# A change to a kernel

A Trainium2 kernel in Tile for eight cores. Each change is traced through the code before it is run; then its result is given, and at the end why.

## The inputs

From the reference program:

~~~python
D_MODEL = 1024
BATCH = 1
SEQ = 1024
DEPTH = 1
GRID_W = 64
CTX_LEN = 256
SSD_HEADS = 16
SSD_HEAD_DIM = 64
SSD_INNER = SSD_HEADS * SSD_HEAD_DIM
SSD_GROUPS = 2
SSD_STATE = 128
SSD_CONV = 5
SSD_CHUNK = 128
SSD_XBC = SSD_INNER + 2 * SSD_GROUPS * SSD_STATE
SSD_COLS = SSD_XBC + 2 * SSD_HEADS
FFT_GROUPS = 4
FFT_GROUP_DIM = 128
FFT_WIDTH = FFT_GROUPS * FFT_GROUP_DIM
GMLP_GROUPS = 4
GMLP_GROUP_DIM = 128
GMLP_WIDTH = GMLP_GROUPS * GMLP_GROUP_DIM
GMLP_CHUNK = 128
N_BRANCH = 3
D_FF = 2816
FFN_CONV = 3
EPS = 1e-6
OFF_DT = SSD_XBC
OFF_Z = SSD_COLS
OFF_FFT = OFF_Z + SSD_INNER
OFF_GMLP = OFF_FFT + FFT_WIDTH
OFF_GATE = OFF_GMLP + 2 * GMLP_WIDTH
IN_COLS = OFF_GATE + N_BRANCH * D_MODEL
IN_SPLIT = (OFF_DT, OFF_Z, OFF_FFT, OFF_GMLP, OFF_GATE)
kernel_name = "hybrid_ssd_fnet_gmlp_convffn_dit"
_first_inputs = setup_float32
_narrow_inputs = setup_float32
~~~

The reference program's inputs, by name, type and shape, before any split over the cores:

~~~text
x: bfloat16 [1, 1024, 1024]
c: bfloat16 [1, 1024]
ctx: bfloat16 [1, 256, 1024]
c_ctx: bfloat16 [1024]
w_mod: bfloat16 [1, 1024, 6144]
b_mod: bfloat16 [1, 6144]
norm1_w: bfloat16 [1, 1024]
w_in: bfloat16 [1, 1024, 7200]
ssd_conv_w: bfloat16 [1, 5, 1536]
ssd_conv_b: bfloat16 [1, 1536]
ssd_a_log: bfloat16 [1, 2, 16]
ssd_dt_bias: bfloat16 [1, 2, 16]
ssd_d: bfloat16 [1, 16]
ssd_norm_w: bfloat16 [1, 1024]
gmlp_w_s: bfloat16 [1, 4, 128, 128]
gmlp_b_s: bfloat16 [1, 4, 128]
w_ssd_o: bfloat16 [1, 1024, 1024]
w_fft_o: bfloat16 [1, 512, 1024]
w_gmlp_o: bfloat16 [1, 512, 1024]
w_out: bfloat16 [1, 1024, 1024]
norm2_w: bfloat16 [1, 1024]
ffn_w_up: bfloat16 [1, 1024, 5632]
ffn_conv_w: bfloat16 [1, 3, 5632]
ffn_conv_b: bfloat16 [1, 5632]
ffn_w_down: bfloat16 [1, 2816, 1024]
final_norm_w: bfloat16 [1024]
~~~

## The kernel

This version passes the check below.

~~~python
import math
import numpy as np
import ml_dtypes
from concourse import mybir
import concourse.bass as bass
AF = mybir.ActivationFunctionType
OP = mybir.AluOpType
BF = mybir.dt.bfloat16
F32 = mybir.dt.float32
EPS = 1e-6
RG = [list(range(8))]
def input_shard_spec():
    return {}
def _consts():
    i = np.arange(128)
    k, q = i[:, None], i[None, :]
    ident = (k == q)
    cst = np.concatenate([ident, k <= q, k >= q, np.ones((128, 128)), k > q, k < q], axis=1)
    ang = 2 * np.pi * np.outer(i, i) / 128.0
    s = 1.0 / math.sqrt(128.0)
    dft = np.stack([np.concatenate([np.cos(ang[:, 64 * h:64 * h + 64]), np.sin(ang[:, 64 * h:64 * h + 64])], axis=1)
                    for h in (0, 1, 0, 1, 0, 1, 0, 1)]) * s
    l = np.arange(512).reshape(4, 128)
    kk = np.arange(512)
    seq = np.zeros((128, 4, 2, 2, 512), np.float64)
    for par in range(2):
        a = 2 * np.pi * ((l[:, :, None] * (2 * kk + par)[None, None, :]) % 1024) / 1024.0
        seq[:, :, par, 0, :] = np.cos(a).transpose(1, 0, 2) / 32.0
        seq[:, :, par, 1, :] = -np.sin(a).transpose(1, 0, 2) / 32.0
    b = ml_dtypes.bfloat16
    return cst.astype(np.float32).astype(b), dft.astype(b), seq.reshape(128, 8192).astype(b)
def kernel(tc, ins, outs):
    nc = tc.nc
    V, A, G, T, SY = nc.vector, nc.scalar, nc.gpsimd, nc.tensor, nc.sync
    DEP = mybir.DependencyInfo(mybir.DependencyClass.Sync, mybir.DependencyReason.DATA)
    def gate(load, after):
        if after is not None:
            tc.add_manual_dep(load.ins, after.ins.name, DEP, reason="pace")
        return load
    cst_np, dft_np, seq_np = _consts()
    cst_d = nc.inline_tensor(cst_np, name="cst_tab")
    dft_d = nc.inline_tensor(dft_np, name="dft_tab")
    seq_d = nc.inline_tensor(seq_np, name="seq_tab")
    pid = SY.partition_id()
    pida = A.partition_id()
    def mm(out, lhsT, rhs, start, stop):
        return T.matmul(out, lhsT, rhs, start=start, stop=stop)
    with tc.sbuf_pool(name="P", bufs=1) as P, tc.psum_pool(name="PS", bufs=1) as PP:
        def ps(shape, dt=F32):
            return PP.tile(shape, dt, tag="ps", name="ps", bufs=5)
        def pj(shape, dt=F32):
            return PP.tile(shape, dt, tag="pj", name="pj", bufs=3)
        w_in = ins["w_in"][0].rearrange("(k p) c -> p k c", p=128)
        cst = P.tile([128, 6, 128], BF, name="cst")
        x_own = P.tile([128, 1024], BF, name="x_own")
        grecv = P.tile([128, 8, 384], BF, name="grecv")
        fgrecv = [P.tile([128, 8, 64], BF, name="fgrecv%d" % h) for h in range(2)]
        yrecv = P.tile([128, 8, 130], BF, name="yrecv")
        prmA = P.tile([128, 56], F32, name="prmA")
        prm = P.tile([128, 40], F32, name="prm")
        fcp = P.tile([128, 4, 44], F32, name="fcp")
        ab = P.tile([128, 2, 512], F32, name="ab")
        A2 = P.tile([128, 8], F32, name="A2")
        SH2 = P.tile([128, 8], F32, name="SH2")
        g12b = P.tile([128, 2, 1024], BF, name="g12b")
        fnwb = P.tile([128, 1024], BF, name="fnwb")
        ident = cst[:, 0, :]
        mh = P.tile([128, 2], F32, name="mh")
        V.memset(mh[:], -0.5)
        def rsq(ap):
            G.tensor_tensor(ap, ap, mh[:ap.shape[0], 0:ap.shape[1]], OP.pow)
        WA = P.tile([128, 8, 1024], BF, tag="WA", name="wssd")
        WB = P.tile([128, 8, 1024], BF, tag="WB", name="wfg")
        WC = P.tile([128, 8, 1024], BF, tag="WC", name="wout")
        hlT = P.tile([128, 8, 1280], BF, tag="K20b", name="hlT")
        xq = [P.tile([128, 4, 1024], BF, tag="K20a%d" % h, name="xq%d" % h) for h in range(2)]
        xq.append(P.tile([128, 2, 1024], BF, tag="K10", name="xq2"))
        wmod1 = P.tile([128, 8, 256], BF, tag="K4", name="wmod1")
        w_tok = P.tile([128, 8, 768], BF, tag="K12b", name="w_tok")
        S_ctx = tc.sbuf_pool(name="S", bufs=1)
        S = S_ctx.__enter__()
        pre = S.tile([128, 1], F32, name="pre")
        A.activation(pre[:], mh[:, 0:1], AF.Silu)
        grp = pid // 4
        g4 = pid // 2
        offs = [pid * 128, 1024 + grp * 128, 1280 + grp * 128]
        cv = S.tile([128, 2, 8], BF, name="cv")
        A.dma_start(out=cv[:, 0, :], in_=ins["c"][0].rearrange("(p k) -> p k", p=128))
        A.dma_start(out=cv[:, 1, :], in_=ins["c_ctx"].rearrange("(p k) -> p k", p=128))
        cstr = cst_d[:, :].rearrange("p (a b) -> p a b", a=6)
        A.dma_start(out=cst[:, 0, :], in_=cstr[:, 0, :])
        prowA = S.tile([56, 128], BF, name="prowA")
        A.dma_start(out=prowA[0:8, :], in_=ins["norm1_w"][0].rearrange("(a b) -> a b", b=128))
        A.dma_start(out=prowA[8:56, :], in_=ins["b_mod"][0].rearrange("(a b) -> a b", b=128))
        wm = ins["w_mod"][0].rearrange("(p k) c -> p k c", p=128)
        xv = ins["x"][0].rearrange("(q c p) f -> q p c f", q=2, p=128)
        SY.dma_start(out=xq[0][:, 0:2, :], in_=xv[0, :, 0:2, :])
        SY.dma_start(out=xq[0][:, 2:4, :], in_=xv[0, :, 2:4, :])
        SY.dma_start(out=wmod1[:], in_=wm[:, :, bass.ds(pid * 256, 256)])
        SY.dma_start(out=xq[1][:, 0:2, :], in_=xv[1, :, 0:2, :])
        SY.dma_start(out=xq[1][:, 2:4, :], in_=xv[1, :, 2:4, :])
        sc = S.tile([128, 8, 2], BF, name="silc")
        A.activation(sc[:].rearrange("p k v -> p v k"), cv[:], AF.Silu)
        sm1i = S.tile([128, 4], F32, name="sm1i")
        sm1 = S.tile([128, 16, 2], F32, name="sm1")
        pm = ps([128, 4])
        for t in range(2):
            for k in range(8):
                mm(pm[:, 2 * t:2 * t + 2], wmod1[:, k, t * 128:(t + 1) * 128], sc[:, k, :], k == 0, k == 7)
        first = V.tensor_copy(sm1i[:], pm[:])
        gate(SY.dma_start(out=xq[2][:], in_=ins["ctx"][0].rearrange("(c p) f -> p c f", p=128)), first)
        w_dt = S.tile([128, 8, 2, 2], BF, name="w_dt")
        for d in range(2):
            SY.dma_start(out=w_dt[:, :, d, :], in_=w_in[:, :, bass.ds(1536 + 16 * d + pid * 2, 2)])
        w_xbc = P.tile([128, 8, 3, 128], BF, tag="wx", name="w_xbc")
        for j in (2, 0, 1):
            SY.dma_start(out=w_xbc[:, :, j, :], in_=w_in[:, :, bass.ds(offs[j], 128)])
        prow = S.tile([40, 128], BF, name="prow")
        SY.dma_start(out=prow[0:8, :], in_=ins["norm2_w"][0].rearrange("(a b) -> a b", b=128))
        SY.dma_start(out=prow[8:16, :], in_=ins["ssd_norm_w"][0].rearrange("(a b) -> a b", b=128))
        cw = ins["ssd_conv_w"][0]
        cbv = ins["ssd_conv_b"]
        for j in (2, 0, 1):
            SY.dma_start(out=prow[16 + 5 * j:21 + 5 * j, :], in_=cw[:, bass.ds(offs[j], 128)])
            SY.dma_start(out=prow[31 + j:32 + j, :], in_=cbv[:, bass.ds(offs[j], 128)])
        SY.dma_start(out=prow[34:35, :], in_=ins["gmlp_b_s"][0][bass.ds(g4, 1), :])
        hc = S.tile([128, 10], BF, name="hc")
        SY.dma_start(out=hc[:, 0:4].rearrange("p (a b) -> p a b", a=2),
                     in_=ins["ssd_dt_bias"][0][:, bass.ds(pid * 2, 2)].partition_broadcast(128))
        SY.dma_start(out=hc[:, 4:8].rearrange("p (a b) -> p a b", a=2),
                     in_=ins["ssd_a_log"][0][:, bass.ds(pid * 2, 2)].partition_broadcast(128))
        SY.dma_start(out=hc[:, 8:10], in_=ins["ssd_d"][0][bass.ds(pid * 2, 2)].partition_broadcast(128))
        SY.dma_start(out=cst[:, 1:6, :], in_=cstr[:, 1:6, :])
        w_f = S.tile([128, 8, 128], BF, name="w_f")
        SY.dma_start(out=w_f[:], in_=w_in[:, :, bass.ds(2592 + g4 * 128, 128)])
        dftc = S.tile([128, 128], BF, name="dftc")
        SY.dma_start(out=dftc[:], in_=dft_d[bass.ds(pid, 1), :, :].rearrange("a p c -> (a p) c"))
        SY.dma_start(out=w_tok[:, :, 0:128], in_=w_in[:, :, bass.ds(1568 + pid * 128, 128)])
        SY.dma_start(out=w_tok[:, :, 128:192], in_=w_in[:, :, bass.ds(3104 + pid * 64, 64)])
        SY.dma_start(out=w_tok[:, :, 192:256], in_=w_in[:, :, bass.ds(3616 + pid * 64, 64)])
        SY.dma_start(out=w_tok[:, :, 384:768], in_=w_in[:, :, bass.ds(4128 + pid * 384, 384)])
        with tc.collective(replica_groups=RG, shared_outs=[sm1[:]], sems=1) as cc:
            inc = cc.remote_dma_broadcast_einops(sm1[:].rearrange("p (r t) v -> p r (t v)", r=8), sm1i[:],
                                                 remote_sem=cc.sems[0], repeat="R p f -> S p R f")
            cc.wait_inc(cc.sems[0], inc, acquire=[sm1[:]])
        ptp = pj([128, 56], BF)
        T.transpose(ptp[:], prowA[:], ident[:56, :56])
        V.tensor_copy(prmA[:], ptp[:])
        NW1, BM = 0, 8
        mod1 = S.tile([128, 16, 2], F32, name="mod1")
        A1 = S.tile([128, 8, 2], F32, name="A1")
        with tc.high_priority():
            V.tensor_tensor(mod1[:], sm1[:], prmA[:, BM:BM + 16].unsqueeze(2).to_broadcast([128, 16, 2]), OP.add)
            V.scalar_tensor_tensor(A1[:], mod1[:, 8:16, :], 1.0,
                                   prmA[:, NW1:NW1 + 8].unsqueeze(2).to_broadcast([128, 8, 2]), OP.add, OP.mult)
        ss = S.tile([128, 10], F32, name="ss")
        dgr = S.tile([128, 10, 128], BF, tag="dg", name="dgr")
        def stats(p2):
            for c in (2 * p2, 2 * p2 + 1):
                xc = xq[c // 4][:, c % 4, :]
                if c not in (1, 3, 5):
                    sq = S.tile([128, 1024], BF, tag="sq", name="sq")
                    A.activation(sq[:], xc, AF.Square, accum_out=ss[:, c:c + 1])
                else:
                    sq = S.tile([128, 1024], BF, tag="sqd", name="sqd")
                    V.tensor_tensor_reduce(sq[:], xc, xc, 1.0, 0.0, OP.mult, OP.add, ss[:, c:c + 1])
            sp = ss[:, 2 * p2:2 * p2 + 2]
            V.tensor_scalar(sp, sp, 1.0 / 1024, EPS, OP.mult, OP.add)
            rsq(sp)
            for c in (2 * p2, 2 * p2 + 1):
                V.tensor_scalar(dgr[:, c, :], ident, ss[:, c:c + 1], None, OP.mult)
        for q in range(2):
            stats(2 * q)
            stats(2 * q + 1)
            banks = [(pj if k % 8 in (1, 3, 5) else ps)([128, 4, 128]) for k in range(8)]
            for c in range(4):
                for k in range(8):
                    mm(banks[k][:, c, :], xq[q][:, c, k * 128:(k + 1) * 128], dgr[:, 4 * q + c, :], True, True)
            for k in range(8):
                o = hlT[:, k, q * 512:(q + 1) * 512].rearrange("p (c t) -> p c t", c=4)
                if k % 2 == 0:
                    A.activation(o, banks[k][:], AF.Identity, bias=mod1[:, k, 0:1], scale=A1[:, k, 0:1])
                else:
                    V.tensor_scalar(o, banks[k][:], A1[:, k, 0:1], mod1[:, k, 0:1], OP.mult, OP.add)
        stats(4)
        for k2 in range(4):
            bank = (ps, pj)[k2 % 2]([128, 2, 2, 128])
            for q in range(2):
                for c in range(2):
                    k = 2 * k2 + q
                    mm(bank[:, q, c, :], xq[2][:, c, k * 128:(k + 1) * 128], dgr[:, 8 + c, :], True, True)
            for q in range(2):
                k = 2 * k2 + q
                o = hlT[:, k, 1024:1280].rearrange("p (c t) -> p c t", c=2)
                if k2 % 2 == 0:
                    last_ev = A.activation(o, bank[:, q], AF.Identity, bias=mod1[:, k, 1:2], scale=A1[:, k, 1:2])
                else:
                    V.tensor_scalar(o, bank[:, q], A1[:, k, 1:2], mod1[:, k, 1:2], OP.mult, OP.add)
        ptp2 = ps([128, 40], BF)
        T.transpose(ptp2[:, 0:35], prow[0:35, :], ident[:35, :35])
        V.tensor_copy(prm[:, 0:35], ptp2[:, 0:35])
        NW2, SNW, CW, CB, BS = 0, 8, 16, 31, 34
        dg = S.tile([128, 2, 5, 128], BF, tag="dg", name="dg")
        for j in range(2):
            for t in range(5):
                V.tensor_scalar(dg[:, j, t, :], ident, prm[:, CW + 5 * j + t:CW + 5 * j + t + 1], None, OP.mult)
        wmod2 = P.tile([128, 8, 512], BF, tag="K10", name="wmod2")
        SY.dma_start(out=x_own[:], in_=ins["x"][0][bass.ds(pid * 128, 128), :])
        gate(SY.dma_start(out=wmod2[:], in_=wm[:, :, bass.ds(2048 + pid * 512, 512)]), None)
        seqA = [P.tile([128, 2, 2, 2, 512], BF, tag="K20a%d" % h, name="seq%d" % h) for h in range(2)]
        for h in range(2):
            SY.dma_start(out=seqA[h][:], in_=seq_d[:, 4096 * h:4096 * h + 4096].rearrange(
                "p (c a b k) -> p c a b k", c=2, a=2, b=2))
        wsr = S.tile([128, 128], BF, name="wsr")
        gate(SY.dma_start(out=wsr[:], in_=ins["gmlp_w_s"][0][bass.ds(g4, 1), :, :].rearrange("a q s -> (a q) s")), None)
        frow = [S.tile([88, 128], BF, name="frow%d" % i) for i in range(2)]
        fw = ins["ffn_conv_w"][0].rearrange("j (a b) -> j a b", b=128)
        for j in range(3):
            gate(SY.dma_start(out=frow[j // 2][44 * (j % 2):44 * (j % 2) + 44, :], in_=fw[j]), None)
        gate(SY.dma_start(out=frow[1][44:88, :], in_=ins["ffn_conv_b"][0].rearrange("(a b) -> a b", b=128)), None)
        gate(SY.dma_start(out=fnwb[:], in_=ins["final_norm_w"][:].partition_broadcast(128)), None)
        for h in range(2):
            gate(SY.dma_start(out=WB[:, 4 * h:4 * h + 4, :], in_=ins[("w_fft_o", "w_gmlp_o")[h]][0].rearrange("(k p) c -> p k c", p=128)), None)
        for h in range(2):
            gate(SY.dma_start(out=WA[:, 4 * h:4 * h + 4, :], in_=ins["w_ssd_o"][0].rearrange("(k p) c -> p k c", p=128)[:, 4 * h:4 * h + 4, :]), None)
        for h in range(2):
            gate(SY.dma_start(out=WC[:, 4 * h:4 * h + 4, :], in_=ins["w_out"][0].rearrange("(k p) c -> p k c", p=128)[:, 4 * h:4 * h + 4, :]), None)
        cT = [S.tile([128, 1284], BF, name="cT%d" % j) for j in range(3)]
        def off(c):
            return c * 128 if c < 8 else 1028 + (c - 8) * 128
        for j in (2, 0, 1):
            raw = S.tile([128, 1288], BF, tag="raw", name="raw", bufs=2)
            V.memset(raw[:, 0:2], 0.0)
            V.memset(raw[:, 1026:1030], 0.0)
            V.memset(raw[:, 1286:1288], 0.0)
            for n3, (t0, n, o) in enumerate(((0, 512, 2), (512, 512, 514), (1024, 256, 1030))):
                pr = pj([128, 512])
                for k in range(8):
                    mm(pr[:, :n], w_xbc[:, k, j, :], hlT[:, k, t0:t0 + n], k == 0, k == 7)
                if n3 == 0:
                    V.tensor_copy(raw[:, o:o + n], pr[:, :n])
                else:
                    A.copy(raw[:, o:o + n], pr[:, :n])
            if j == 2:
                pdt = ps([128, 10, 4])
                for c in range(10):
                    for k in range(8):
                        mm(pdt[:, c, :], hlT[:, k, c * 128:(c + 1) * 128], w_dt[:, k, :, :].rearrange("p a b -> p (a b)"), k == 0, k == 7)
            cb = prm[:, CB + j:CB + j + 1]
            if j == 2:
                acc = S.tile([128, 1284], F32, tag="acc", name="acc")
                V.tensor_scalar(acc[:], raw[:, 0:1284], prm[:, CW + 5 * j:CW + 5 * j + 1], cb, OP.mult, OP.add)
                for t in range(1, 5):
                    V.scalar_tensor_tensor(acc[:], raw[:, t:t + 1284], prm[:, CW + 5 * j + t:CW + 5 * j + t + 1], acc[:],
                                           OP.mult, OP.add)
                A.activation(cT[j][:], acc[:], AF.Silu)
            else:
                for (t0, n) in ((0, 512), (512, 512), (1028, 256)):
                    pc = ps([128, 512])
                    for t in range(5):
                        mm(pc[:, :n], dg[:, j, t, :], raw[:, t0 + t:t0 + t + n], t == 0, t == 4)
                    A.activation(cT[j][:, t0:t0 + n], pc[:, :n], AF.Silu, bias=cb)
        xT, BT, CT = cT
        w_fT = S.tile([128, 8, 128], BF, tag="w_fT", name="w_fT")
        pf = pj([128, 8, 128], BF)
        for k in range(8):
            T.transpose(pf[:, k, :], w_f[:, k, :], ident)
        A.copy(w_fT[:], pf[:])
        for h in range(2):
            pw = pj([128, 4, 128])
            for k in range(4):
                mm(pw[:, k, :], w_fT[:, 4 * h + k, :], dftc[:], True, True)
            A.copy(w_tok[:, 4 * h:4 * h + 4, 256:384], pw[:])
        hcf = S.tile([128, 10], F32, name="hcf")
        V.tensor_copy(hcf[:], hc[:])
        eal = S.tile([128, 4], F32, name="eal")
        gate(A.activation(eal[:], hcf[:, 4:8], AF.Exp), last_ev)
        dtv = S.tile([128, 10, 4], F32, name="dtv")
        V.tensor_tensor(dtv[:], pdt[:], hcf[:, 0:4].unsqueeze(1).to_broadcast([128, 10, 4]), OP.add)
        dte = S.tile([128, 10, 4], F32, name="dte")
        A.activation(dte[:], dtv[:], AF.Abs)
        A.activation(dte[:], dte[:], AF.Exp, scale=-1.0)
        A.activation(dte[:], dte[:], AF.Ln, bias=1.0)
        dt = S.tile([128, 10, 4], F32, name="dt")
        V.scalar_tensor_tensor(dt[:], dtv[:], 0.0, dte[:], OP.max, OP.add)
        la = S.tile([128, 10, 4], F32, name="la")
        V.scalar_tensor_tensor(la[:], dt[:], -1.0, eal[:].unsqueeze(1).to_broadcast([128, 10, 4]), OP.mult, OP.mult)
        lhl = S.tile([128, 2, 40], BF, name="lhl")
        laf = la[:].rearrange("p c j -> p (c j)")
        V.tensor_copy(lhl[:, 0, :], laf)
        V.tensor_tensor(lhl[:, 1, :], laf, lhl[:, 0, :], OP.subtract)
        pcum = ps([128, 5, 40])
        for kd in range(5):
            for b in range(2):
                mm(pcum[:, kd, :], cst[:, kd + 1, :], lhl[:, b, :], b == 0, b == 1)
        E = S.tile([128, 5, 10, 4], F32, name="E")
        A.activation(E[:].rearrange("p a c j -> p a (c j)"), pcum[:], AF.Exp)
        Ein = S.tile([128, 8, 4], F32, name="Ein")
        V.tensor_copy(Ein[:, :, 0:2], E[:, 0, 0:8, 0:2])
        V.tensor_copy(Ein[:, :, 2:4], E[:, 1, 0:8, 2:4])
        idD = S.tile([128, 2, 128], BF, name="idD")
        for h in range(2):
            V.tensor_scalar(idD[:, h, :], ident, hcf[:, 8 + h:9 + h], None, OP.mult)
        sm2i = S.tile([128, 8], F32, name="sm2i")
        sm2 = S.tile([128, 32, 2], F32, name="sm2")
        pm2 = pj([128, 8])
        for t in range(4):
            for k in range(8):
                mm(pm2[:, 2 * t:2 * t + 2], wmod2[:, k, t * 128:(t + 1) * 128], sc[:, k, :], k == 0, k == 7)
        V.tensor_copy(sm2i[:], pm2[:])
        with tc.collective(replica_groups=RG, shared_outs=[sm2[:]], sems=1) as cc:
            inc = cc.remote_dma_broadcast_einops(sm2[:].rearrange("p (r t) v -> p r (t v)", r=8), sm2i[:],
                                                 remote_sem=cc.sems[0], repeat="R p f -> S p R f")
            cc.wait_inc(cc.sems[0], inc, acquire=[sm2[:]])
        x_tok = S.tile([128, 10, 128], BF, tag="raw", bufs=2, name="x_tok")
        B_tok = S.tile([128, 10, 128], BF, tag="raw", bufs=2, name="B_tok")
        for src, dst in ((xT, x_tok), (BT, B_tok)):
            for (c0, n) in ((0, 8), (8, 2)):
                pt = ps([128, 8, 128], BF)
                for c in range(n):
                    T.transpose(pt[:, c, :], src[:, off(c0 + c):off(c0 + c) + 128], ident)
                V.tensor_copy(dst[:, c0:c0 + n, :], pt[:, 0:n, :])
        xdt = P.tile([128, 8, 4, 64], BF, tag="K10", name="xdt")
        xw = S.tile([128, 10, 4, 64], BF, name="xw")
        wE = S.tile([128, 10, 4], F32, name="wE")
        for d in range(2):
            V.tensor_tensor(wE[:, :, 2 * d:2 * d + 2], E[:, 3 + d, :, 2 * d:2 * d + 2], dt[:, :, 2 * d:2 * d + 2], OP.mult)
        xt4 = x_tok[:].rearrange("p c (h e) -> p c h e", h=2)
        for d in range(2):
            V.tensor_tensor(xw[:, :, 2 * d:2 * d + 2, :], xt4,
                            wE[:, :, 2 * d:2 * d + 2].unsqueeze(3).to_broadcast([128, 10, 2, 64]), OP.mult)
        for d in range(2):
            G.tensor_tensor(xdt[:, :, 2 * d:2 * d + 2, :], xt4[:, 0:8],
                            dt[:, 0:8, 2 * d:2 * d + 2].unsqueeze(3).to_broadcast([128, 8, 2, 64]), OP.mult)
        st = S.tile([128, 10, 4, 64], BF, tag="acc", name="st")
        for c2 in range(5):
            pst = ps([128, 2, 256])
            for q in range(2):
                c = 2 * c2 + q
                mm(pst[:, q, :], B_tok[:, c, :], xw[:, c, :, :].rearrange("p a e -> p (a e)"), True, True)
            A.copy(st[:, 2 * c2:2 * c2 + 2, :, :].rearrange("p c a e -> p c (a e)"), pst[:])
        prev = P.tile([128, 8, 4, 64], BF, tag="K4", name="prev")
        for d, eng, order in ((0, V, [8, 9] + list(range(8))), (1, G, [9, 8] + list(range(7, -1, -1)))):
            cur = None
            for n, c in enumerate(order):
                if c < 8:
                    A.copy(prev[:, c, 2 * d:2 * d + 2, :], cur[:])
                if n == 9:
                    break
                nxt = S.tile([128, 2, 64], F32, tag="S%d" % d, name="Sst", bufs=2)
                if n == 0:
                    eng.tensor_copy(nxt[:], st[:, c, 2 * d:2 * d + 2, :])
                elif d == 0:
                    for h in range(2):
                        eng.scalar_tensor_tensor(nxt[:, h, :], cur[:, h, :], E[:, 2, c, 2 * d + h:2 * d + h + 1],
                                                 st[:, c, 2 * d + h, :], OP.mult, OP.add)
                else:
                    eng.tensor_tensor(nxt[:], cur[:], E[:, 2, c, 2 * d:2 * d + 2].unsqueeze(2).to_broadcast([128, 2, 64]), OP.mult)
                    eng.tensor_tensor(nxt[:], nxt[:], st[:, c, 2 * d:2 * d + 2, :], OP.add)
                cur = nxt
        sz = S.tile([128, 8, 128], BF, name="sz")
        uv = S.tile([128, 8, 128], BF, tag="sqd", name="uv")
        Pt = S.tile([128, 8, 128], BF, tag="sq", name="Pt")
        tokmm = []
        for c in range(8):
            pa = pj([128, 384])
            for k in range(8):
                i = mm(pa[:], hlT[:, k, c * 128:(c + 1) * 128], w_tok[:, k, 0:384], k == 0, k == 7)
            tokmm.append(i)
            tz = S.tile([128, 2, 128], F32, tag="tz", name="tz", bufs=2)
            x2 = S.tile([128, 128], F32, tag="x2", name="x2", bufs=2)
            A.copy(Pt[:, c, :], pa[:, 256:384])
            A.activation(tz[:, 0, :], pa[:, 0:128], AF.Tanh, scale=0.5)
            A.activation(x2[:], pa[:, 128:256], AF.Square, scale=math.sqrt(0.044715))
            V.scalar_tensor_tensor(x2[:], x2[:], 1.0, pa[:, 128:256], OP.add, OP.mult)
            A.activation(tz[:, 1, :], x2[:], AF.Tanh, scale=math.sqrt(2 / math.pi))
            V.scalar_tensor_tensor(sz[:, c, :], tz[:, 0, :], 1.0, pa[:, 0:128], OP.add, OP.mult)
            V.scalar_tensor_tensor(uv[:, c, :], tz[:, 1, :], 1.0, pa[:, 128:256], OP.add, OP.mult)
        gsend = P.tile([128, 8, 384], BF, tag="wx", name="gsend")
        gmm = []
        def gate_unit(u):
            j, n = u % 3, u // 3
            pg = pj([128, 512])
            for k in range(8):
                mm(pg[:], w_tok[:, k, 384 + j * 128:384 + (j + 1) * 128], hlT[:, k, n * 512:(n + 1) * 512], k == 0, k == 7)
            A.activation(gsend[:, 4 * n:4 * n + 4, j * 128:(j + 1) * 128], pg[:].rearrange("p (c t) -> p c t", c=4),
                         AF.Tanh, scale=0.5)
        gate_unit(0)
        gate_unit(1)
        mod2 = S.tile([128, 32], F32, name="mod2")
        V.tensor_tensor(mod2[:], sm2[:, :, 0], prmA[:, BM + 16:BM + 48], OP.add)
        V.scalar_tensor_tensor(A2[:], mod2[:, 16:24], 1.0, prm[:, NW2:NW2 + 8], OP.add, OP.mult)
        V.tensor_copy(SH2[:], mod2[:, 8:16])
        for gi, t0 in ((0, 0), (1, 24)):
            for h in range(2):
                gb = S.tile([128, 4, 128], BF, tag="gb", name="gb", bufs=2)
                G.tensor_copy(gb[:], mod2[:, t0 + 4 * h:t0 + 4 * h + 4].unsqueeze(2).to_broadcast([128, 4, 128]))
                pg = pj([128, 4, 128])
                for k in range(4):
                    mm(pg[:, k, :], gb[:, k, :], ident, True, True)
                A.mul(g12b[:, gi, h * 512:(h + 1) * 512], pg[:].rearrange("p a b -> p (a b)"), (0.5, 1.0)[gi])
        for i in range(2):
            pfr = pj([128, 88], BF)
            T.transpose(pfr[:], frow[i][:], ident[:88, :88])
            V.tensor_copy(fcp[:, 2 * i:2 * i + 2, :], pfr[:].rearrange("p (a b) -> p a b", a=2))
        for k in range(8):
            V.tensor_tensor(WC[:, k, :], WC[:, k, :], g12b[:, 0, :], OP.mult)
        ysend = P.tile([128, 8, 130], BF, name="ysend")
        yssq = S.tile([128, 8], F32, name="yssq")
        for c in range(8):
            R = S.tile([128, 2, 2, 128], BF, tag="R", name="R", bufs=3)
            for d in range(2):
                for h in range(2):
                    V.tensor_scalar(R[:, d, h, :], cst[:, 1 + d, :], la[:, c, 2 * d + h:2 * d + h + 1], None, OP.mult)
            pd = ps([128, 2, 256])
            for d in range(2):
                mm(pd[:, d, :], cst[:, 4 + d, :], R[:, d, :, :].rearrange("p h q -> p (h q)"), True, True)
            L = S.tile([128, 2, 2, 128], BF, tag="L", name="L", bufs=3)
            A.activation(L[:].rearrange("p d h q -> p d (h q)"), pd[:], AF.Exp)
            pcb = ps([128, 128])
            o = off(c)
            mm(pcb[:], BT[:, o:o + 128], CT[:, o:o + 128], True, True)
            cbm = S.tile([128, 2, 128], BF, tag="cbm", name="cbm", bufs=2)
            V.tensor_tensor(cbm[:], pcb[:].unsqueeze(1).to_broadcast([128, 2, 128]), cst[:, 1:3, :], OP.mult)
            for h in range(2):
                V.tensor_tensor(L[:, :, h, :], L[:, :, h, :], cbm[:], OP.mult)
            py = ps([128, 384])
            for h in range(2):
                yh = py[:, 64 * h:64 * h + 64]
                mm(yh, idD[:, h, :], x_tok[:, c, 64 * h:64 * h + 64], True, False)
                for d in range(2):
                    mm(yh, L[:, d, h, :], xdt[:, c, 2 * d + h, :], False, d == 1)
            mm(py[:, 128:384], CT[:, o:o + 128], prev[:, c, :, :].rearrange("p a e -> p (a e)"), True, True)
            yo = S.tile([128, 4, 64], F32, tag="yo", name="yo", bufs=2)
            V.tensor_tensor(yo[:], py[:, 128:384].rearrange("p (a e) -> p a e", a=4),
                            Ein[:, c, :].unsqueeze(2).to_broadcast([128, 4, 64]), OP.mult)
            yy = S.tile([128, 128], F32, tag="yy", name="yy", bufs=2)
            V.tensor_tensor(yy[:], yo[:, 0:2, :].rearrange("p a e -> p (a e)"), yo[:, 2:4, :].rearrange("p a e -> p (a e)"), OP.add)
            V.tensor_tensor(yy[:], yy[:], py[:, 0:128], OP.add)
            V.tensor_tensor(ysend[:, c, 0:128], yy[:], sz[:, c, :], OP.mult)
            last_y = A.activation(yy[:], ysend[:, c, 0:128], AF.Square, accum_out=yssq[:, c:c + 1])
            if c in (0, 1, 3, 5):
                gate_unit(2 + (c + 1) // 2)
        V.tensor_copy(ysend[:, :, 128], yssq[:])
        V.tensor_tensor(ysend[:, :, 129], yssq[:], ysend[:, :, 128], OP.subtract)
        fgsend = [S.tile([128, 8, 64], BF, name="fgsend%d" % h) for h in range(2)]
        wsT = S.tile([128, 128], BF, name="wsT")
        pws = pj([128, 128], BF)
        T.transpose(pws[:], wsr[:], ident)
        A.mul(wsT[:], pws[:], 0.25)
        bs = S.tile([128, 1], F32, name="bs")
        V.tensor_scalar(bs[:], prm[:, BS:BS + 1], 0.5, None, OP.mult)
        psg = pj([128, 8, 64])
        mm(psg[:], wsT[:], uv[:, :, 64:128], True, True)
        V.scalar_tensor_tensor(fgsend[1][:], psg[:], bs[:], uv[:, :, 0:64], OP.add, OP.mult)
        Pf = S.tile([128, 2, 4, 128], BF, tag="w_fT", name="Pf")
        V.tensor_tensor(Pf[:, 0, :, :], Pt[:, 0:4, :], Pt[:, 4:8, :], OP.add)
        V.tensor_tensor(Pf[:, 1, :, :], Pt[:, 0:4, :], Pt[:, 4:8, :], OP.subtract)
        yfT = S.tile([64, 512, 2], BF, name="yfT")
        for par in range(2):
            pfy = pj([64, 512])
            n = 0
            for c in range(4):
                for b in range(2):
                    mm(pfy[:], Pf[:, par, c, 64 * b:64 * b + 64], seqA[c // 2][:, c % 2, par, b, :], n == 0, n == 7)
                    n += 1
            A.copy(yfT[:, :, par], pfy[:])
        ptf = pj([128, 8, 64], BF)
        yfv = yfT[:].rearrange("p a b -> p (a b)")
        for c in range(8):
            T.transpose(ptf[:, c, :], yfv[:, c * 128:(c + 1) * 128], ident[:64, :64])
        V.tensor_copy(fgsend[0][:], ptf[:])
        with tc.collective(replica_groups=RG, shared_outs=[grecv[:], yrecv[:], fgrecv[0][:], fgrecv[1][:]], sems=4) as cc:
            legs = [(gsend, grecv), (ysend, yrecv), (fgsend[1], fgrecv[1]), (fgsend[0], fgrecv[0])]
            incs = [cc.remote_dma_broadcast_einops(dst[:], src[:].rearrange("p s f -> p (s f)"),
                                                   remote_sem=sem, rearrange="R p (S f) -> S p R f")
                    for (src, dst), sem in zip(legs, cc.sems)]
            for (_, dst), sem, inc in zip(legs, cc.sems, incs):
                cc.wait_inc(sem, inc, acquire=[dst[:]])
        yss = P.tile([128, 2], F32, name="yss")
        got_y = V.reduce_sum(yss[:], yrecv[:].rearrange("p (g r) f -> p g r f", g=2)[:, :, :, 128:130], axis=mybir.AxisListType.XY)
        wu = ins["ffn_w_up"][0].rearrange("(k p) (s i c) -> p k s i c", p=128, s=2, c=256)
        wup = [None] * 11
        def load_up(i, view, after):
            wup[i] = view
            for s in range(2):
                gate(SY.dma_start(out=view[:, :, s, :], in_=wu[:, :, s, i, :]), after)
        for n, (tag, cnt) in enumerate((("K20a0", 1), ("K20a1", 1), ("K20b", 2), ("K12b", 1), ("K10", 1))):
            t = P.tile([128, cnt, 8, 2, 256], BF, tag=tag, name="wupk%d" % n)
            for q in range(cnt):
                i = [0, 1, 2, 4, 5][n] + q
                load_up(i, t[:, q], got_y)
        S_ctx.__exit__(None, None, None)
        with tc.sbuf_pool(name="M", bufs=1, reuse_waits="tile") as M:
            for i in range(6, 11):
                t = M.tile([128, 8, 2, 256], BF, tag="wm", bufs=3, name="wupm%d" % i)
                load_up(i, t[:], got_y)
            yn = M.tile([128, 1024], BF, tag="yn", name="yn")
            V.tensor_scalar(yss[:], yss[:], 1.0 / 2048, EPS, OP.mult, OP.add)
            rsq(yss[:])
            for g in range(2):
                V.tensor_scalar(yn[:, g * 512:(g + 1) * 512].rearrange("p (r f) -> p r f", r=4),
                                yrecv[:, 4 * g:4 * g + 4, 0:128], yss[:, g:g + 1], 0.5, OP.mult, OP.mult)
            yT = M.tile([128, 8, 128], BF, name="yT")
            for g in range(2):
                pty = ps([128, 4, 128], BF)
                for t in range(4):
                    T.transpose(pty[:, t, :], yn[:, (4 * g + t) * 128:(4 * g + t + 1) * 128], ident)
                V.tensor_tensor(yT[:, 4 * g:4 * g + 4, :], pty[:],
                                prm[:, SNW + 4 * g:SNW + 4 * g + 4].unsqueeze(2).to_broadcast([128, 4, 128]), OP.mult)
            gfl = grecv[:].rearrange("p r f -> p (r f)")
            tb = M.tile([128, 2, 512], F32, name="tb")
            t0 = M.tile([128, 2, 512], F32, name="t0")
            mT = M.tile([128, 8, 128], BF, name="mT")
            def branch(b, w, src, nk, dst):
                for h in range(2):
                    pb = ps([128, 4, 128])
                    for o in range(4):
                        for t in range(nk):
                            mm(pb[:, o, :], w[:, t, (4 * h + o) * 128:(4 * h + o + 1) * 128], src[:, t, :], t == 0, t == nk - 1)
                    g0 = b * 1024 + h * 512
                    V.scalar_tensor_tensor(dst[:, h, :], gfl[:, g0:g0 + 512], 1.0, pb[:].rearrange("p a b -> p (a b)"),
                                           OP.add, OP.mult)
            branch(0, WA, yT, 8, t0)
            fT = P.tile([128, 8, 128], BF, name="fT")
            for b in (1, 0):
                ptm = ps([128, 4, 128], BF)
                for t in range(4):
                    T.transpose(ptm[:, t, :], fgrecv[b][:, 2 * t:2 * t + 2, :].rearrange("p a b -> p (a b)"), ident)
                A.copy(fT[:, 4 * b:4 * b + 4, :], ptm[:])
                branch(1 + b, WB[:, 4 * b:4 * b + 4], fT[:, 4 * b:4 * b + 4], 4, (ab, tb)[b])
                if b == 1:
                    for h in range(2):
                        G.tensor_tensor(t0[:, h, :], t0[:, h, :], tb[:, h, :], OP.add)
            for h in range(2):
                V.tensor_tensor(mT[:, 4 * h:4 * h + 4, :].rearrange("p a b -> p (a b)"), t0[:, h, :], ab[:, h, :], OP.add)
            xr = M.tile([128, 1024], F32, name="xr")
            x2sq = M.tile([128, 1024], BF, tag="yn", name="x2sq")
            s2 = M.tile([128, 2], F32, name="s2")
            for h in range(2):
                hs = slice(h * 512, (h + 1) * 512)
                po = ps([128, 512])
                for t in range(8):
                    mm(po[:], mT[:, t, :], WC[:, t, hs], t == 0, t == 7)
                V.tensor_tensor(xr[:, hs], po[:], x_own[:, hs], OP.add)
                A.activation(x2sq[:, hs], xr[:, hs], AF.Square, accum_out=s2[:, h:h + 1])
            r2 = M.tile([128, 1], F32, name="r2")
            pre2 = M.tile([128, 1], F32, name="pre2")
            A.activation(pre2[:], s2[:, 0:1], AF.Silu)
            hot = ps([128, 512])
            for i in range(14):
                mm(hot[:], mT[:, 0, :], WC[:, 0, 0:512], True, True)
            V.tensor_tensor(r2[:], s2[:, 0:1], s2[:, 1:2], OP.add)
            V.tensor_scalar(r2[:], r2[:], 1.0 / 1024, EPS, OP.mult, OP.add)
            rsq(r2[:])
            xn2 = M.tile([128, 1024], BF, name="xn2")
            for h in range(2):
                V.tensor_scalar(xn2[:, h * 512:(h + 1) * 512], xr[:, h * 512:(h + 1) * 512], r2[:], None, OP.mult)
            h2T = M.tile([128, 8, 128], BF, name="h2T")
            pths = [ps([128, 4, 128], BF) for _ in range(2)]
            for t in range(8):
                pth = pths[t % 2][:, t // 2:t // 2 + 1, :]
                T.transpose(pth[:, 0, :], xn2[:, t * 128:(t + 1) * 128], ident)
            for t in range(8):
                pth = pths[t % 2][:, t // 2:t // 2 + 1, :]
                if t % 2 == 0:
                    V.tensor_scalar(h2T[:, t, :], pth[:, 0, :], A2[:, t:t + 1], SH2[:, t:t + 1], OP.mult, OP.add)
                else:
                    A.activation(h2T[:, t, :], pth[:, 0, :], AF.Identity, bias=SH2[:, t:t + 1], scale=A2[:, t:t + 1])
            wd = ins["ffn_w_down"][0].rearrange("(i p) c -> p i c", p=128)
            wdn = []
            for n, (tag, i0, cnt) in enumerate((("WB", 0, 8), ("WA", 8, 8), ("WC", 16, 6))):
                t = P.tile([128, 8, 1024], BF, tag=tag, name="wdn%d" % n)
                for q in range(0, cnt, 2):
                    SY.dma_start(out=t[:, q:q + 2, :], in_=wd[:, i0 + q:i0 + q + 2, :])
                wdn += [t[:, q, :] for q in range(cnt)]
            gT = M.tile([128, 22, 128], BF, name="gT")
            pdn = [ps([128, 512]) for _ in range(2)]
            def up(i2):
                pu = pj([128, 2, 2, 128])
                for s in range(2):
                    for q in range(2):
                        for k in range(8):
                            mm(pu[:, s, q, :], wup[i2][:, k, s, q * 128:(q + 1) * 128], h2T[:, k, :], k == 0, k == 7)
                ca = M.tile([128, 2, 2, 128], F32, tag="ca", name="ca", bufs=4)
                for s in range(2):
                    for q in range(2):
                        ti = s * 22 + 2 * i2 + q
                        A.activation(ca[:, s, q, :], pu[:, s, q, :], AF.Identity, bias=fcp[:, 3, ti:ti + 1],
                                     scale=fcp[:, 1, ti:ti + 1])
                        cr = ca[:, s, q, :].rearrange("p (r t) -> p r t", r=2)
                        pr = pu[:, s, q, :].rearrange("p (r t) -> p r t", r=2)
                        V.scalar_tensor_tensor(cr[:, :, 1:64], pr[:, :, 0:63], fcp[:, 0, ti:ti + 1], cr[:, :, 1:64],
                                               OP.mult, OP.add)
                        V.scalar_tensor_tensor(cr[:, :, 0:63], pr[:, :, 1:64], fcp[:, 2, ti:ti + 1], cr[:, :, 0:63],
                                               OP.mult, OP.add)
                sa = M.tile([128, 2, 128], F32, tag="sa", name="sa", bufs=2)
                A.activation(sa[:], ca[:, 0, :, :], AF.Silu)
                G.tensor_tensor(gT[:, 2 * i2:2 * i2 + 2, :], sa[:], ca[:, 1, :, :], OP.mult)
            def down(i2):
                for q in range(2):
                    i = 2 * i2 + q
                    for h in range(2):
                        mm(pdn[h][:], gT[:, i, :], wdn[i][:, h * 512:(h + 1) * 512], i == 0, i == 21)
            for i2 in range(11):
                up(i2)
                if i2 >= 6:
                    down(i2 - 6)
            for i2 in range(5, 11):
                down(i2)
            s3 = M.tile([128, 2], F32, name="s3")
            for h in range(2):
                hs = slice(h * 512, (h + 1) * 512)
                V.tensor_tensor(tb[:, h, :], pdn[h][:], g12b[:, 1, hs], OP.mult)
                V.tensor_tensor(xr[:, hs], xr[:, hs], tb[:, h, :], OP.add)
                A.activation(x2sq[:, hs], xr[:, hs], AF.Square, accum_out=s3[:, h:h + 1])
            V.tensor_tensor(r2[:], s3[:, 0:1], s3[:, 1:2], OP.add)
            V.tensor_scalar(r2[:], r2[:], 1.0 / 1024, EPS, OP.mult, OP.add)
            rsq(r2[:])
            fo = M.tile([128, 1024], BF, tag="yn", name="fo")
            fin = [P.tile([128, 8, 512], BF, tag="K20a%d" % h, name="fin%d" % h) for h in range(2)]
            for h in range(2):
                hs = slice(h * 512, (h + 1) * 512)
                V.scalar_tensor_tensor(fo[:, hs], xr[:, hs], r2[:], fnwb[:, hs], OP.mult, OP.mult)
            with tc.collective(replica_groups=RG, shared_outs=[f[:] for f in fin], sems=2) as cc:
                for h in range(2):
                    inc = cc.remote_dma_broadcast_einops(fin[h][:], fo[:, h * 512:(h + 1) * 512],
                                                         remote_sem=cc.sems[h], repeat="R p f -> S p R f")
                for h in range(2):
                    cc.wait_inc(cc.sems[h], inc, acquire=[fin[h][:]])
            ov = outs[0][0].rearrange("(r p) f -> p r f", r=8)
            for h in range(2):
                SY.dma_start(out=ov[:, :, h * 512:(h + 1) * 512], in_=fin[h][:])
~~~

## The check

Each version is built for the chip and then run in the instruction-level simulator with its race detector on. The run must end, and the outputs must be finite and agree with the reference within bounds. A version can fail by a data race, a semaphore race, a deadlock, NaN or inf, wrong values, a read of memory that it has not written, or a refusal by the build. The simulator fills memory that was never written with NaN and refuses most reads of bytes that still belong to an earlier tile. Tile gives a tile its slot at its first write; tiles of one tag take their slots in the order in which the code first writes them, while other ready work may be reordered; a deadlock over slots is found when the kernel is built.

## Change 1, to the kernel above

~~~diff
--- before.py
+++ after.py
@@ -3,6 +3,8 @@
 import ml_dtypes
 from concourse import mybir
 import concourse.bass as bass
+from concourse.libnrt import CoreAddress
+from concourse.replica_groups import get_dma_mask_from_physical, logical_to_physical_core_id
 AF = mybir.ActivationFunctionType
 OP = mybir.AluOpType
 BF = mybir.dt.bfloat16
@@ -622,12 +624,21 @@
             for h in range(2):
                 hs = slice(h * 512, (h + 1) * 512)
                 V.scalar_tensor_tensor(fo[:, hs], xr[:, hs], r2[:], fnwb[:, hs], OP.mult, OP.mult)
+            ov = outs[0][0].rearrange("(r p) f -> p r f", r=8)
             with tc.collective(replica_groups=RG, shared_outs=[f[:] for f in fin], sems=2) as cc:
-                for h in range(2):
-                    inc = cc.remote_dma_broadcast_einops(fin[h][:], fo[:, h * 512:(h + 1) * 512],
-                                                         remote_sem=cc.sems[h], repeat="R p f -> S p R f")
-                for h in range(2):
-                    cc.wait_inc(cc.sems[h], inc, acquire=[fin[h][:]])
-            ov = outs[0][0].rearrange("(r p) f -> p r f", r=8)
-            for h in range(2):
-                SY.dma_start(out=ov[:, :, h * 512:(h + 1) * 512], in_=fin[h][:])
+                for arm in tc.SwitchCoreId([mybir.EngineType.Pool, mybir.EngineType.SP]):
+                    r = arm.logical % 8
+                    first_lg = arm.logical - r
+                    root_phys = logical_to_physical_core_id(first_lg, arm.node_id_4)
+                    root = CoreAddress.from_physical(root_phys)
+                    mask = get_dma_mask_from_physical(arm.pa.phys, root_phys)
+                    for h in range(2):
+                        cc.remote_dma(fin[h][:, r, :], fo[:, h * 512:(h + 1) * 512], remote_sem=cc.sems[h],
+                                      pid=root.pnc, routing_id=root.rid, dma_engine_mask=mask)
+                    if r == 0:
+                        total = sum(bin(get_dma_mask_from_physical(
+                            logical_to_physical_core_id(first_lg + q, arm.node_id_4), root_phys)).count("1")
+                            for q in range(8))
+                        for h in range(2):
+                            cc.wait_inc(cc.sems[h], total, acquire=[fin[h][:]])
+                            SY.dma_start(out=ov[:, :, h * 512:(h + 1) * 512], in_=fin[h][:])
~~~

### Trace

1. The diff, in order.
   - The imports add `CoreAddress`, `get_dma_mask_from_physical` and `logical_to_physical_core_id`.
   - `ov` moves above the collective and is unchanged.
   - Two `remote_dma_broadcast_einops` calls become two `cc.remote_dma` calls per arm of `tc.SwitchCoreId([Pool, SP])`. They touch `fo`, `fin[h][:, r, :]` and `cc.sems[h]`.
   - The two `wait_inc` calls move under `if r == 0` with a computed `total`.
   - The two output stores on SP move under the same condition.
   - No PSUM bank, pool tag or tile shape changes.

2. Shapes. `fo[:, h * 512:(h + 1) * 512]` is 128 by 512 BF. `fin[h]` is 128 by 8 by 512 BF, so `fin[h][:, r, :]` is also 128 by 512, or 1024 bytes per partition. For r = 0 it covers bytes 0 to 1023 of each row, for r = 3 bytes 3072 to 4095, for r = 7 bytes 7168 to 8191. The eight senders' slices are disjoint and together fill all 8192 bytes. The destination partitions come from dim 0 alone, as the Trainium skill requires of DMA patterns in SBUF. Source and destination are both BF, so no cast arises.

3. Rows of the output. Core r loads `x_own` from `bass.ds(pid * 128, 128)`, so its `fo` holds tokens 128r to 128r+127. `ov` is `(r p) f -> p r f` with r=8, so slot r goes to those same tokens. For h = 0 the store covers columns 0 to 511, for h = 1 columns 512 to 1023. The order matches the old broadcast, whose `S p R f` also placed the sender by rank. This holds if `arm.logical % 8` equals `pid`, which the group `list(range(8))` and a first core at `arm.logical - r` support.

4. Slot of `fin`. Tag `K20a0` has held `xq[0]`, `seqA[0]`, then `wupk0`, and now `fin0`; `K20a1` follows the same course. Can a fast core write the root's `fin0` while the root's `up(0)` still reads `wup[0]` there? `shared_outs=[f[:] for f in fin]` still names both tiles for all eight cores, so the collective declares the same buffers as before. The root needs every core's `grecv` and `yrecv` data earlier, but that alone would not protect this slot. The protection is the collective's readiness exchange, whose declaration line did not change. Its inner lines are not printed.

5. Source readiness. `V.scalar_tensor_tensor(fo[:, hs], ...)` writes both halves before the block in program order. Each arm reads `fo` as a tile operand, giving a RAW dependence for h = 0 and h = 1. `fo` shares tag `yn` with `x2sq`, whose last write is the `AF.Square` activation feeding `s3`; `r2`, and therefore `fo`, depends on `s3`. No later tile takes `yn`, so nothing overwrites `fo` while a sender is still reading it.

6. Semaphore counts. Sender q uses `get_dma_mask_from_physical(arm.pa.phys, root_phys)`, with its own physical id first and the root second. The root's sum calls the same function with `logical_to_physical_core_id(first_lg + q, ...)` and `root_phys`, for q = 0 to 7, in the same order. If mask q has m_q bits, `total` is m_0 + ... + m_7, the root's transfer to itself included; the root also issues its two `cc.remote_dma` calls before `if r == 0`. Does the hardware's count of 16 contradict a popcount? The Trainium skill explains the 16 as one increment per participating engine, with the HWDGE sequencer supplying the rest for a local DMA. A transfer with an explicit engine mask and a remote semaphore may count its mask engines; the skill does not state that call's increment, so the popcount is plausible but not proved by a printed line.

7. Can a partial set of increments meet the wait? `cc.sems[0]` receives only h = 0 transfers and `cc.sems[1]` only h = 1. Each wait asks for the sum of all eight contributions, so it cannot pass while one engine of one sender is missing. Two streams do not share a semaphore here, which is the hazard the Trainium skill warns about for DMAs in flight.

8. Wait placement. On cores 1 to 7 no `wait_inc` runs, and none is needed for data: every `pid=root.pnc` target is the root, so their own `cc.sems` stay at 0 and nobody reads their `fin`. On core 0 the order is wait sem 0, store h = 0, wait sem 1, store h = 1. Could the wait for h = 1 starve because sends follow it? Both sends of every arm are issued in the loop above the waits, so no cycle arises from the printed order.

9. Neighbours on SP. The store reads `fin[h][:]`, which `acquire=[fin[h][:]]` names immediately before. If the wait sits on Pool and the store on SP, the queues alone give no order; the acquire is what records the tile dependence. `SwitchCoreId` names both Pool and SP, so both take part in the arm. The store is an ordinary HWDGE copy of 128 partitions, legal from SP. Control flow runs as a discrete unit, and nothing after the block needs interleaving with it.

10. Removed writes. Formerly every core stored its own full output; now only the core with r = 0 does. Cores 1 to 7 leave `outs[0]` unwritten. This matters only if the comparison reads another core's copy. The result was replicated, and the gather deliberately completes one full copy at rank 0: 8 slots times 2 halves cover all 1024 by 1024 values. Which copy is compared is not printed.

11. Weighing. Numerics, shapes, slot order and count symmetry hold. The riskiest new access is the root's store of `fin[h]`, closed by `cc.wait_inc(cc.sems[h], total, acquire=[fin[h][:]])`. The remaining risks are unwritten outputs on seven cores, which would show as NaN if compared, then an increment that differs from the popcount, which would hang. No printed line makes either certain, so the forecast is a pass with moderate confidence.

Verdict before the run: it passes the check (chance of passing: 57 in 100).

### Result

The version passed the check.

## Why change 1 passed

A near version read memory that it had not written, or went out of bounds:

~~~text
concourse.bass_interp.WorkerFailure: Worker process crashed during simulation: 5 (exit code 1), 6 (exit code 1), 7 (exit code 1)
Worker 5 raised RuntimeError: Attempt to read data for sbuf tensor fin0_2336 (id: 233) accessed memory that's potentially conflicting with
- wupk0_1443 (line 491, id: 182)
(The other workers' errors are in this exception's `raised`, and on stderr.)
~~~

From that version to this one:

~~~diff
--- before.py
+++ after.py
@@ -625,6 +625,7 @@
                 hs = slice(h * 512, (h + 1) * 512)
                 V.scalar_tensor_tensor(fo[:, hs], xr[:, hs], r2[:], fnwb[:, hs], OP.mult, OP.mult)
+            ov = outs[0][0].rearrange("(r p) f -> p r f", r=8)
             with tc.collective(replica_groups=RG, shared_outs=[f[:] for f in fin], sems=2) as cc:
-                for arm in tc.SwitchCoreId([mybir.EngineType.Pool]):
+                for arm in tc.SwitchCoreId([mybir.EngineType.Pool, mybir.EngineType.SP]):
                     r = arm.logical % 8
                     first_lg = arm.logical - r
@@ -641,5 +642,3 @@
                         for h in range(2):
                             cc.wait_inc(cc.sems[h], total, acquire=[fin[h][:]])
-            ov = outs[0][0].rearrange("(r p) f -> p r f", r=8)
-            for h in range(2):
-                SY.dma_start(out=ov[:, :, h * 512:(h + 1) * 512], in_=fin[h][:])
+                            SY.dma_start(out=ov[:, :, h * 512:(h + 1) * 512], in_=fin[h][:])
~~~

On cores 1 to 7 nothing arrives in `fin`: every `cc.remote_dma` is addressed to `pid=root.pnc`. So a read of `fin` on those cores would find slots `K20a0` and `K20a1` still holding the earlier tile's data. This version avoids that because `SY.dma_start(out=ov[:, :, h * 512:(h + 1) * 512], in_=fin[h][:])` stands under `if r == 0`, inside the arm, and SP is listed in `tc.SwitchCoreId([mybir.EngineType.Pool, mybir.EngineType.SP])`.

The near version listed Pool alone and left the store after the collective, where every core ran it. Worker 5's message names `fin0_2336` against `wupk0_1443`: `fin0` takes `K20a0`, where `wupk0` held the up-projection weights, and core 4 had received nothing over them.

On the root, `cc.wait_inc` itself stops no engine; it declares the count, and `acquire=[fin[h][:]]` makes the later store wait for it. The store is in the same arm, so it waits for that arm's `total`. The eight senders fill slots 0 to 7, 8 by 1024 = 8192 bytes per partition in each `fin[h]`, so the store finds every byte written. The rule comes from the check (no read of bytes that belong to an earlier tile) and the message.

On a chip. No chip run of this version is shown, and a pass in the simulator leaves that open.

The trace in hindsight. Steps 8 and 9 decided it: nobody on cores 1 to 7 reads `fin`, and `acquire=` holds the root's store. Step 8's "Both sends of every arm are issued in the loop above the waits, so no cycle arises" assumes a wait that executes, and step 9 supposes "If the wait sits on Pool". By default `wait_inc` executes nothing; the store waits, and so does the end of the kernel. Step 8's "their own `cc.sems` stay at 0" is false: the arms of cores 1 to 7 announce nothing, and the join pads them up to the largest count over the arms. That is why the near version's store, placed after the join, went ahead on those cores and read the old bytes instead of hanging. Step 5's "`r2`, and therefore `fo`, depends on `s3`" is true. The pass settles, for the simulator, step 6's guess that the popcount equals the increments and step 10's left-out comparison of unwritten outputs. Step 4 rested on unprinted lines of the collective. Step 7's "Two streams do not share a semaphore here" overlooks that eight senders share each one; the full sum in `total` is what makes that safe. Step 11's "an increment that differs from the popcount, which would hang" holds only if too few arrive; surplus increments, which nothing orders against the wait, would be reported by the detector.

To carry over. When a broadcast becomes a gather to one core, check that every read of the gathered buffer moves under the same core condition, in the arm whose `acquire=` covers it, with the reading engine listed in the switch.
